# A change to a kernel

A Trainium2 kernel in Tile for eight cores. Each change is traced through the code before it is run; then its result is given, and at the end why.

## The inputs

From the reference program:

~~~python
D_MODEL = 1024
BATCH = 1
SEQ = 512
DEPTH = 1
N_MEM = 256
RMS_EPS = 1e-6
GN_EPS = 1e-5
ATT_HEADS = 8
ATT_HEAD_DIM = 64
ATT_WIDTH = ATT_HEADS * ATT_HEAD_DIM
ROT_DIM = ATT_HEAD_DIM // 4
ROPE_THETA = 500000.0
DILATED_PATTERNS = ((128, 1), (512, 4), (2048, 16))
RET_HEADS = 4
RET_HEAD_DIM = 128
RET_WIDTH = RET_HEADS * RET_HEAD_DIM
RET_CHUNK = 128
RET_ROPE_THETA = 10000.0
MIX_WIDTH = ATT_WIDTH + RET_WIDTH
IN_PROJ_WIDTH = 3 * ATT_WIDTH + 4 * RET_WIDTH
XATT_HEADS = 4
XATT_HEAD_DIM = D_MODEL // XATT_HEADS
FFN_HIDDEN = -(-(8 * D_MODEL) // (3 * 256)) * 256
kernel_name = "hymba_dilated_retention_hybrid_layer"
_drawn_inputs = setup_float32
def setup_float32(seed: int = 0) -> dict:
    key = jax.random.key(0)
    ks = jax.random.split(key, 20)
    def w(k, shape, fan_in):
        return jax.random.normal(k, shape, jnp.float32) * (fan_in ** -0.5)
    def gain(k, n):
        return 1.0 + 0.05 * jax.random.normal(k, (DEPTH, n), jnp.float32)
    return {
        "x": jax.random.normal(ks[0], (BATCH, SEQ, D_MODEL), jnp.float32),
        "mem": jax.random.normal(ks[1], (BATCH, N_MEM, D_MODEL), jnp.float32),
        "pre_mix_g": gain(ks[2], D_MODEL),
        "post_mix_g": gain(ks[3], D_MODEL),
        "w_in": w(ks[4], (DEPTH, D_MODEL, IN_PROJ_WIDTH), D_MODEL),
        "attn_gn_g": gain(ks[5], ATT_WIDTH),
        "ret_gn_g": gain(ks[6], RET_WIDTH),
        "w_out": w(ks[7], (DEPTH, MIX_WIDTH, D_MODEL), MIX_WIDTH),
        "pre_mem_g": gain(ks[8], D_MODEL),
        "post_mem_g": gain(ks[9], D_MODEL),
        "mem_norm_g": gain(ks[10], D_MODEL),
        "w_q_mem": w(ks[11], (DEPTH, D_MODEL, D_MODEL), D_MODEL),
        "w_kv_mem": w(ks[12], (DEPTH, D_MODEL, 2 * D_MODEL), D_MODEL),
        "w_o_mem": w(ks[13], (DEPTH, D_MODEL, D_MODEL), D_MODEL),
        "pre_ffn_g": gain(ks[14], D_MODEL),
        "post_ffn_g": gain(ks[15], D_MODEL),
        "w_gate_up": w(ks[16], (DEPTH, D_MODEL, 2 * FFN_HIDDEN), D_MODEL),
        "w_down": w(ks[17], (DEPTH, FFN_HIDDEN, D_MODEL), FFN_HIDDEN),
    }
def setup_float32(seed=0):
    import zlib
    import numpy as np
    out = dict(_drawn_inputs(seed))
    spreads = {}
    factors = {'ret_gn_g': 2.731}
    for name, (base, spread) in spreads.items():
        noise = np.random.default_rng([zlib.crc32(name.encode()), seed]).standard_normal(out[name].shape)
        drawn = base * np.exp(spread * noise) if base else spread * noise
        out[name] = __import__('jax').numpy.asarray(drawn.astype(out[name].dtype))
    for name, factor in factors.items():
        out[name] = (out[name] * factor).astype(out[name].dtype)
    return out
def setup_inputs():
    return {k: jnp.asarray(v).astype(jnp.bfloat16) for k, v in setup_float32(0).items()}
~~~

## The kernel

This version passes the check below.

~~~python
import math
import ml_dtypes
import numpy as np
import concourse.bass as bass
from concourse import mybir
F32 = mybir.dt.float32
BF = mybir.dt.bfloat16
AF = mybir.ActivationFunctionType
OP = mybir.AluOpType
AX = mybir.AxisListType
GROUPS = [list(range(8))]
def input_shard_spec():
    return {"w_down": (None, ("core_a", "core_b", "hbm"), None)}
def _tables():
    p = np.arange(128)
    pos = (np.arange(4)[None, :] * 128 + p[:, None]).astype(np.float64)
    ident = np.eye(128)
    causal = (p[None, :] >= p[:, None]).astype(np.float64)
    inv = 10000.0 ** (-(np.arange(0, 128, 2) / 128.0))
    ang = pos[:, :, None] * inv
    cosr = np.cos(ang).reshape(128, 256)
    sinr = np.sin(ang).reshape(128, 256)
    inva = 500000.0 ** (-(np.arange(0, 16, 2) / 16.0))
    anga = pos[:, :, None] * inva
    ca, sa = np.cos(anga), np.sin(anga)
    acos = np.repeat(np.concatenate([ca, ca], -1)[:, :, None, :], 2, axis=2).reshape(128, 128)
    asin = np.repeat(np.concatenate([-sa, sa], -1)[:, :, None, :], 2, axis=2).reshape(128, 128)
    bfa = np.concatenate([acos, asin], 1).astype(ml_dtypes.bfloat16)
    bfb = np.concatenate([causal, cosr, sinr], 1).astype(ml_dtypes.bfloat16)
    delta = 384 + p[:, None] - np.arange(512)[None, :]
    c = ((delta >= 0) & (delta <= 128)).astype(int) + ((delta >= 0) & (delta % 4 == 0)) + ((delta >= 0) & (delta % 16 == 0))
    amask = np.where(c > 0, 8.0 * np.log(np.maximum(c, 1)), -1e30).astype(np.float32)
    gam = np.zeros((4, 128, 8), np.float32)
    for h in range(4):
        lg = math.log(1.0 - 2.0 ** (-5.0 - h))
        gam[h, :, 0:4] = 4e-5 * np.exp(-2.0 * lg * pos)
        gam[h, :, 4:8] = np.exp(-lg * pos) * 128 ** -0.5
    return ident.astype(ml_dtypes.bfloat16), bfa, bfb, amask, gam
def kernel(tc, ins, outs):
    nc = tc.nc
    out = outs[0]
    V, S, G, T = nc.vector, nc.scalar, nc.gpsimd, nc.tensor
    ident_np, bfa_np, bfb_np, amask_np, gam_np = _tables()
    ident_d = nc.inline_tensor(ident_np, name="c_ident")
    bfa_d = nc.inline_tensor(bfa_np, name="c_bfa")
    bfb_d = nc.inline_tensor(bfb_np, name="c_bfb")
    amask_d = nc.inline_tensor(amask_np, name="c_amask")
    gam_d = nc.inline_tensor(gam_np, name="c_gam")
    dma = nc.sync.dma_start
    pid = nc.sync.partition_id()
    c64 = nc.sync.snap(pid * 64)
    oth64 = nc.sync.snap(((pid // 2) * 2 + 1 - pid % 2) * 64)
    hd = nc.sync.snap(pid // 2)
    c128 = nc.sync.snap(hd * 128)
    h256 = nc.sync.snap(hd * 256)
    c352 = nc.sync.snap(pid * 352)
    ET = mybir.EngineType
    with tc.sbuf_pool(name="sb", bufs=1) as sb, tc.sbuf_pool(name="wk", bufs=2) as wk, tc.psum_pool(name="ps", bufs=1) as ps:
        def B(i, shape, dt=F32):
            return ps.tile(shape, dt, tag=f"b{i}", name=f"b{i}")
        yA = sb.tile([128, 8, 64], BF, name="yA")
        GA = sb.tile([128, 8, 8, 128], BF, name="GA")
        VOA = sb.tile([128, 8, 1024], BF, name="VOA")
        hA = [sb.tile([128, 2, 8, 64], BF, name=f"hA{i}") for i in range(4)]
        RA = sb.tile([128, 8, 64], F32, name="RA")
        pA = [sb.tile([128, 8, 256], BF, name=f"pA{i}") for i in range(2)]
        oA = [sb.tile([128, 8, 256], BF, name=f"oA{i}") for i in range(2)]
        every = [yA, GA, VOA, *hA, RA, *pA, *oA]
        with tc.collective(replica_groups=GROUPS, shared_outs=[e[:] for e in every], sems=len(every)) as cc, tc.manual_schedule(engines={ET.PE, ET.Pool, ET.Activation, ET.DVE}):
            def send(i, src, **kw):
                inc = cc.remote_dma_broadcast_einops(every[i][:], src, remote_sem=cc.sems[i], **kw)
                cc.wait_inc(cc.sems[i], inc, acquire=[every[i][:]])
            grow = sb.tile([128, 128], BF, name="grow")
            grow2 = sb.tile([128, 128], BF, name="grow2")
            V.memset(grow[:], 0.0)
            V.memset(grow2[:], 0.0)
            nhalf = sb.tile([128, 8], F32, name="nhalf")
            V.memset(nhalf[:], -0.5)
            ones1 = sb.tile([1, 64], BF, name="ones1")
            V.memset(ones1[:], 1.0)
            warm = sb.tile([128, 512], BF, name="warm")
            V.memset(warm[:], 0.0)
            ident = sb.tile([128, 128], BF, name="ident")
            S.dma_start(out=ident[:], in_=ident_d[:, :])
            S.dma_start(out=grow[0:8, :], in_=ins["pre_mix_g"][0, :].rearrange("(k p) -> k p", p=128))
            x_sb = sb.tile([128, 4, 1024], BF, tag="a8", name="x_sb")
            dma(out=x_sb[:, 0, :], in_=ins["x"][0, 0:128, :])
            for t in range(1, 4):
                dma(out=x_sb[:, t, :], in_=ins["x"][0, t * 128:(t + 1) * 128, :])
            win = ins["w_in"][0].rearrange("(k p) (j c) -> p k j c", p=128, c=512)
            watt = sb.tile([128, 8, 192], BF, tag="d3", name="watt")
            for j in range(3):
                dma(out=watt[:, :, j * 64:(j + 1) * 64], in_=win[:, :, j, bass.ds(c64, 64)])
            bfa = sb.tile([128, 256], BF, name="bfa")
            dma(out=bfa[:], in_=bfa_d[:, :])
            acos = bfa[:, 0:128].rearrange("p (t j f) -> p t j f", t=4, j=2)
            asin = bfa[:, 128:256].rearrange("p (t j f) -> p t j f", t=4, j=2)
            wret = sb.tile([128, 8, 448], BF, tag="c7", name="wret")
            def load_wret(kc):
                ks = slice(kc * 4, kc * 4 + 4)
                dma(out=wret[:, ks, 0:128], in_=win[:, ks, 3, bass.ds(c128, 128)])
                dma(out=wret[:, ks, 128:256], in_=win[:, ks, 4, bass.ds(c128, 128)])
                dma(out=wret[:, ks, 256:320], in_=win[:, ks, 5, bass.ds(c64, 64)])
                dma(out=wret[:, ks, 320:384], in_=win[:, ks, 5, bass.ds(oth64, 64)])
                dma(out=wret[:, ks, 384:448], in_=win[:, ks, 6, bass.ds(c64, 64)])
            load_wret(0)
            amask = sb.tile([128, 512], F32, name="amask")
            dma(out=amask[:], in_=amask_d[:, :])
            load_wret(1)
            mem = sb.tile([128, 1024], BF, tag="e2", name="mem")
            dma(out=mem[:], in_=ins["mem"][0, bass.ds((pid % 2) * 128, 128), :])
            bfb = sb.tile([128, 640], BF, name="bfb")
            dma(out=bfb[:], in_=bfb_d[:, :])
            causal = bfb[:, 0:128]
            cosr = bfb[:, 128:384].rearrange("p (t f) -> p t f", t=4)
            sinr = bfb[:, 384:640].rearrange("p (t f) -> p t f", t=4)
            gam = sb.tile([128, 8], F32, name="gam")
            dma(out=gam[:], in_=gam_d[bass.ds(hd, 1), :, :].rearrange("o p f -> (o p) f"))
            for i, n in enumerate(["mem_norm_g", "pre_mem_g", "pre_ffn_g"]):
                dma(out=grow2[i * 8:(i + 1) * 8, :], in_=ins[n][0, :].rearrange("(k p) -> k p", p=128))
            dma(out=grow2[24:25, 0:64], in_=ins["attn_gn_g"][:, bass.ds(c64, 64)])
            dma(out=grow2[24:25, 64:128], in_=ins["ret_gn_g"][:, bass.ds(c64, 64)])
            wkv = sb.tile([128, 8, 512], BF, tag="a8", name="wkv")
            wkv_v = ins["w_kv_mem"][0].rearrange("(k p) (j c) -> p k j c", p=128, c=1024)
            for j in range(2):
                for kc in range(2):
                    ks = slice(kc * 4, kc * 4 + 4)
                    dma(out=wkv[:, ks, j * 256:(j + 1) * 256], in_=wkv_v[:, ks, j, bass.ds(h256, 256)])
            wq = sb.tile([128, 8, 256], BF, name="wq")
            wq_v = ins["w_q_mem"][0].rearrange("(k p) c -> p k c", p=128)
            for kc in range(2):
                ks = slice(kc * 4, kc * 4 + 4)
                dma(out=wq[:, ks, :], in_=wq_v[:, ks, bass.ds(h256, 256)])
            wo = sb.tile([128, 2, 1024], BF, name="wo")
            wo_v = ins["w_o_mem"][0, bass.ds(h256, 256), :].rearrange("(k p) c -> p k c", p=128)
            for k in range(2):
                dma(out=wo[:, k, :], in_=wo_v[:, k, :])
            xown = sb.tile([128, 512], BF, name="xown")
            for n in range(2):
                dma(out=xown[n * 64:(n + 1) * 64, :], in_=ins["x"][0, bass.ds(c64, 64), n * 512:(n + 1) * 512])
            prow = sb.tile([1, 3, 1024], BF, name="prow")
            for i, nme in enumerate(["post_mix_g", "post_mem_g", "post_ffn_g"]):
                dma(out=prow[:, i, :], in_=ins[nme][0:1, :])
            wout = sb.tile([128, 8, 1024], BF, name="wout")
            for rc_ in range(4):
                for b in range(2):
                    dma(out=wout[b * 64:(b + 1) * 64, rc_ * 2:rc_ * 2 + 2, :], in_=ins["w_out"][0, b * 512 + rc_ * 128:b * 512 + rc_ * 128 + 128, :].rearrange("(r p) c -> p r c", p=64))
            def rsq(ssum, n, eps, name, w=1):
                v = sb.tile([128, w], F32, name=name + "v")
                r = sb.tile([128, w], F32, name=name)
                V.tensor_scalar(v[:], ssum, 1.0 / n, eps, OP.mult, OP.add)
                G.tensor_tensor(r[:], v[:], nhalf[:, 0:w], OP.pow)
                return r, v
            def fill(n, bank):
                wps = B(bank, [128, 512])
                for _ in range(n):
                    T.matmul(wps[:], warm[:, 0:128], warm[:], start=True, stop=True)
            def gk(i, w):
                return gcol[:, i * 8:(i + 1) * 8].unsqueeze(2).to_broadcast([128, 8, w])
            fill(6, 5)
            gcol = sb.tile([128, 40], F32, name="gcol")
            ss1 = sb.tile([128, 4], F32, name="ss1")
            rstd1 = sb.tile([128, 4], F32, name="rstd1")
            xT = sb.tile([128, 8, 512], BF, tag="b8", name="xT")
            attP = [B(i, [128, 2, 256]) for i in range(2)]
            retP = [B(2 + i, [128, 512]) for i in range(3)]
            def att_proj(t):
                for k in range(8):
                    T.matmul(attP[t // 2][:, t % 2, 0:192], xT[:, k, t * 128:(t + 1) * 128], watt[:, k, :], start=(k == 0), stop=(k == 7))
            def ret_proj(t, ks):
                for k in ks:
                    T.matmul(retP[t][:, 0:448], xT[:, k, t * 128:(t + 1) * 128], wret[:, k, :], start=(k == 0), stop=(k == 7))
            c0, c1 = range(4), range(4, 8)
            gps = B(3, [128, 8], BF)
            T.transpose(gps[:], grow[0:8, :], ident[0:8, 0:8])
            V.tensor_copy(gcol[:, 0:8], gps[:])
            for t in range(4):
                junk = wk.tile([128, 1024], BF, tag="junk", name="junk")
                S.activation(junk[:], x_sb[:, t, :], AF.Square, accum_out=ss1[:, t:t + 1])
                if t == 0:
                    for hh in range(2):
                        xp = B(6 + hh, [128, 4, 128], BF)
                        for k in range(4):
                            T.transpose(xp[:, k, :], x_sb[:, 0, (hh * 4 + k) * 128:(hh * 4 + k + 1) * 128], ident[:])
                        V.tensor_tensor(xT[:, hh * 4:hh * 4 + 4, 0:128], xp[:], gcol[:, hh * 4:hh * 4 + 4].unsqueeze(2).to_broadcast([128, 4, 128]), OP.mult)
                else:
                    xp = B((6, 4, 6, 7)[t], [128, 8, 128], BF)
                    for k in range(8):
                        T.transpose(xp[:, k, :], x_sb[:, t, k * 128:(k + 1) * 128], ident[:])
                    V.tensor_tensor(xT[:, :, t * 128:(t + 1) * 128], xp[:], gk(0, 128), OP.mult)
                if t in (1, 2):
                    fill(2, 5)
                sv = wk.tile([128, 1], F32, name="sv")
                G.tensor_scalar(sv[:], ss1[:, t:t + 1], 1.0 / 1024, 1e-6, OP.mult, OP.add)
                G.tensor_tensor(rstd1[:, t:t + 1], sv[:], nhalf[:, 0:1], OP.pow)
            retP.append(B(5, [128, 512]))
            aqkv = sb.tile([128, 4, 192], BF, name="aqkv")
            for tp in range(2):
                for t in (tp * 2, tp * 2 + 1):
                    att_proj(t)
                for t in (tp * 2, tp * 2 + 1):
                    S.activation(aqkv[:, t, :], attP[tp][:, t % 2, 0:192], AF.Copy, scale=rstd1[:, t:t + 1])
            ret_proj(0, c0)
            ret_proj(1, c0)
            qk8 = aqkv[:, :, 0:128].rearrange("p t (j f) -> p t j f", j=2)
            ta = wk.tile([128, 4, 2, 16], F32, name="ta")
            tb = wk.tile([128, 4, 2, 16], F32, name="tb")
            V.tensor_tensor(ta[:], qk8[:, :, :, 0:16], acos, OP.mult)
            V.tensor_tensor(tb[:, :, :, 0:8], qk8[:, :, :, 8:16], asin[:, :, :, 0:8], OP.mult)
            V.tensor_tensor(tb[:, :, :, 8:16], qk8[:, :, :, 0:8], asin[:, :, :, 8:16], OP.mult)
            V.tensor_tensor(qk8[:, :, :, 0:16], ta[:], tb[:], OP.add)
            aTp = B(6, [128, 4, 128], BF)
            for t in range(4):
                T.transpose(aTp[:, t, :], aqkv[:, t, 0:128], ident[:])
            ret_proj(2, c0)
            ret_proj(3, range(2))
            aqT = sb.tile([64, 512], BF, name="aqT")
            akT = sb.tile([64, 512], BF, name="akT")
            V.tensor_copy(aqT[:], aTp[0:64].rearrange("p t f -> p (t f)"))
            S.copy(akT[:], aTp[64:128].rearrange("p t f -> p (t f)"))
            y_sb = sb.tile([128, 4, 128], BF, name="y_sb")
            amx = sb.tile([128, 4], F32, name="amx")
            anb = sb.tile([128, 4], F32, name="anb")
            al = sb.tile([128, 4], F32, name="al")
            aO = B(7, [128, 4, 64])
            ape, apT = {}, {}
            def att_s(t):
                n = (t + 1) * 128
                asp = B(t % 2, [128, 512])
                T.matmul(asp[:, 0:n], aqT[:, t * 128:(t + 1) * 128], akT[:, 0:n], start=True, stop=True)
                sm = wk.tile([128, 512], F32, tag="sm", name="sm")
                V.tensor_tensor_reduce(sm[:, 0:n], asp[:, 0:n], amask[:, 512 - n:512], 1.0, -3e38, OP.add, OP.max, amx[:, t:t + 1])
                V.tensor_scalar(anb[:, t:t + 1], amx[:, t:t + 1], -0.125, None, OP.mult)
                ape[t] = wk.tile([128, 512], BF, name=f"pe{t % 2}")
                S.activation(ape[t][:, 0:n], sm[:, 0:n], AF.Exp, bias=anb[:, t:t + 1], scale=0.125, accum_out=al[:, t:t + 1])
            def att_t(t0):
                n = 2 * t0 + 3
                pTp = B(6 if t0 == 0 else 1, [128, 7, 128], BF)
                pT = wk.tile([128, 7, 128], BF, name="pT")
                i = 0
                for t in (t0, t0 + 1):
                    for J in range(t + 1):
                        T.transpose(pTp[:, i, :], ape[t][:, J * 128:(J + 1) * 128], ident[:])
                        apT[t, J] = pT[:, i, :]
                        i += 1
                apT[t0] = (pT, pTp, n)
            def att_tc(t0):
                pT, pTp, n = apT[t0]
                (S.copy if t0 else V.tensor_copy)(pT[:, 0:n], pTp[:, 0:n])
            def att_o(t):
                for J in range(t + 1):
                    T.matmul(aO[:, t, :], apT[t, J], aqkv[:, J, 128:192], start=(J == 0), stop=(J == t))
            rsb = sb.tile([128, 4, 448], BF, name="rsb")
            rrot = sb.tile([128, 4, 2, 128], BF, name="rrot")
            rc = [wk.tile([128, 2, 2, 2, 64], BF, name="rc") for _ in range(2)]
            rs = [wk.tile([128, 2, 2, 2, 64], BF, name="rs") for _ in range(2)]
            def ret_ev(t):
                S.activation(rsb[:, t, :], retP[t][:, 0:448], AF.Copy, scale=rstd1[:, t:t + 1])
            def ret_rope(tp):
                t0 = tp * 2
                q4 = rsb[:, t0:t0 + 2, 0:256].rearrange("p t (a f) -> p t a f", a=4)
                cb = cosr[:, t0:t0 + 2, :].unsqueeze(2).to_broadcast([128, 2, 4, 64])
                sbc = sinr[:, t0:t0 + 2, :].unsqueeze(2).to_broadcast([128, 2, 4, 64])
                V.tensor_tensor(rc[tp][:].rearrange("p t j h f -> p t (j h) f"), q4, cb, OP.mult)
                V.tensor_tensor(rs[tp][:].rearrange("p t j h f -> p t (j h) f"), q4, sbc, OP.mult)
                rc4 = rc[tp][:].rearrange("p t j h f -> p (t j) h f")
                rs4 = rs[tp][:].rearrange("p t j h f -> p (t j) h f")
                ro = rrot[:, t0:t0 + 2].rearrange("p t j (h f) -> p (t j) h f", h=2)
                V.tensor_tensor(ro[:, :, 0, :], rc4[:, :, 0, :], rs4[:, :, 1, :], OP.subtract)
                V.tensor_tensor(ro[:, :, 1, :], rc4[:, :, 1, :], rs4[:, :, 0, :], OP.add)
            ssm = sb.tile([128, 1], F32, name="ssm")
            memn = sb.tile([128, 1024], BF, tag="f2", name="memn")
            att_s(0)
            att_s(1)
            ret_proj(3, range(2, 4))
            att_s(2)
            att_s(3)
            ret_proj(0, c1)
            gps2 = B(0, [128, 64], BF)
            T.transpose(gps2[:, 0:25], grow2[0:25, :], ident[0:25, 0:25])
            pair = sb.tile([128, 256], F32, name="pair")
            G.tensor_tensor(pair[:, 0:128].rearrange("p (a f) -> p a f", a=2), ident[:, 0:64].unsqueeze(1).to_broadcast([128, 2, 64]), ident[:, 64:128].unsqueeze(1).to_broadcast([128, 2, 64]), OP.add)
            G.tensor_tensor(pair[:, 128:256].rearrange("p (a f) -> p a f", a=4), pair[:, 0:32].unsqueeze(1).to_broadcast([128, 4, 32]), pair[:, 32:64].unsqueeze(1).to_broadcast([128, 4, 32]), OP.add)
            ret_proj(1, c1)
            ret_ev(0)
            att_t(0)
            junk = wk.tile([128, 1024], BF, tag="junk", name="junk")
            V.tensor_tensor_reduce(junk[:], mem[:], mem[:], 1.0, 0.0, OP.mult, OP.add, ssm[:])
            vm = sb.tile([128, 1], F32, name="vm")
            rstm = sb.tile([128, 1], F32, name="rstm")
            G.tensor_scalar(vm[:], ssm[:], 1.0 / 1024, 1e-6, OP.mult, OP.add)
            G.tensor_tensor(rstm[:], vm[:], nhalf[:, 0:1], OP.pow)
            att_tc(0)
            ret_ev(1)
            ret_proj(2, c1)
            ret_ev(2)
            ret_rope(0)
            V.tensor_copy(gcol[:, 8:33], gps2[:, 0:25])
            V.tensor_scalar(memn[:], mem[:], rstm[:], None, OP.mult)
            ret_proj(3, c1)
            ret_ev(3)
            rT = [B(2 + j, [128, 4, 128], BF) for j in range(2)]
            def ret_t(tp):
                for t in (tp * 2, tp * 2 + 1):
                    for j in range(2):
                        T.transpose(rT[j][:, t, :], rrot[:, t, j, :], ident[:])
            wqT = sb.tile([128, 2, 1024], BF, name="wqT")
            def wq_t(d, bank):
                wp = B(bank, [128, 8, 128], BF)
                for k in range(8):
                    T.transpose(wp[:, k, :], wq[:, k, d * 128:(d + 1) * 128], ident[:])
                return wp
            def wq_c(wp, d, hh):
                S.copy(wqT[:, d, hh * 512:(hh + 1) * 512], wp[:, hh * 4:hh * 4 + 4, :].rearrange("p k f -> p (k f)"))
            att_t(2)
            att_tc(2)
            rth = sb.tile([128, 4, 64], F32, name="rth")
            S.activation(rth[:], rsb[:, :, 384:448], AF.Tanh, scale=0.5)
            rgs = sb.tile([128, 4, 64], F32, name="rgs")
            G.tensor_tensor(rgs[:], rth[:], rsb[:, :, 384:448], OP.mult)
            G.tensor_tensor(rgs[:], rgs[:], rsb[:, :, 384:448], OP.add)
            att_o(0)
            att_o(1)
            ret_t(0)
            mTp = B(0, [128, 8, 128], BF)
            for k in range(8):
                T.transpose(mTp[:, k, :], memn[:, k * 128:(k + 1) * 128], ident[:])
            ret_rope(1)
            memT = sb.tile([128, 8, 128], BF, name="memT")
            for k in range(4):
                S.activation(memT[:, k, :], mTp[:, k, :], AF.Copy, scale=gcol[:, 8 + k:9 + k])
            att_o(2)
            att_o(3)
            asq = wk.tile([128, 4, 64], F32, name="asq")
            S.activation(asq[:], aO[:], AF.Square)
            for k in range(4, 8):
                S.activation(memT[:, k, :], mTp[:, k, :], AF.Copy, scale=gcol[:, 8 + k:9 + k])
            ret_t(1)
            rqT = sb.tile([128, 512], BF, name="rqT")
            rkT = sb.tile([128, 512], BF, name="rkT")
            V.tensor_copy(rqT[:], rT[0][:].rearrange("p t f -> p (t f)"))
            V.tensor_copy(rkT[:], rT[1][:].rearrange("p t f -> p (t f)"))
            fill(2, 4)
            ass = sb.tile([128, 4], F32, name="ass")
            V.tensor_reduce(ass[:], asq[:], AX.X, OP.add)
            al2 = sb.tile([128, 4], F32, name="al2")
            V.scalar_tensor_tensor(al2[:], al[:], 1e-6, al[:], OP.mult, OP.mult)
            av = sb.tile([128, 4], F32, name="av")
            V.scalar_tensor_tensor(av[:], ass[:], 1.0 / 64, al2[:], OP.mult, OP.add)
            ars = sb.tile([128, 4], F32, name="ars")
            G.tensor_tensor(ars[:], av[:], nhalf[:, 0:4], OP.pow)
            rST = sb.tile([128, 4, 512], BF, name="rST")
            for J, bk in enumerate((6, 1, 2, 3)):
                sp = B(bk, [128, 512])
                n = 512 - 128 * J
                T.matmul(sp[:, 0:n], rkT[:, J * 128:(J + 1) * 128], rqT[:, J * 128:512], start=True, stop=True)
                V.scalar_tensor_tensor(rST[:, J, J * 128:(J + 1) * 128], sp[:, 0:128], gam[:, 4 + J:5 + J], causal, OP.mult, OP.mult)
                if J < 3:
                    S.activation(rST[:, J, (J + 1) * 128:512], sp[:, 128:n], AF.Copy, scale=gam[:, 4 + J:5 + J])
            kvp = B(6, [128, 4, 128])
            kvT = sb.tile([128, 4, 128], BF, name="kvT")
            def kv_mm(d):
                for k in range(8):
                    T.matmul(kvp[:, d, :], wkv[:, k, d * 128:(d + 1) * 128], memT[:, k, :], start=(k == 0), stop=(k == 7))
            wp0 = wq_t(0, 0)
            V.tensor_copy(wqT[:, 0, 0:512], wp0[:, 0:4, :].rearrange("p k f -> p (k f)"))
            wq_c(wp0, 0, 1)
            rO = [B(b, [128, 2, 128]) for b in (4, 5)]
            rst = sb.tile([128, 4, 6], F32, name="rst")
            rmv = sb.tile([128, 4, 2], F32, name="rmv")
            rve = sb.tile([128, 4], F32, name="rve")
            rrs = sb.tile([128, 4], F32, name="rrs")
            rn = sb.tile([128, 4, 64], F32, name="rn")
            for tp in range(2):
                t0 = tp * 2
                for t in (t0, t0 + 1):
                    for J in range(t + 1):
                        T.matmul(rO[tp][:, t - t0, :], rST[:, J, t * 128:(t + 1) * 128], rsb[:, J, 256:384], start=(J == 0), stop=(J == t))
                kv_mm(tp)
                for t in (t0, t0 + 1):
                    V.bn_stats(rst[:, t, :], rO[tp][:, t - t0, :])
                for t in (t0, t0 + 1):
                    V.bn_aggr(rmv[:, t, :], rst[:, t, :])
                V.scalar_tensor_tensor(rve[:, t0:t0 + 2], rmv[:, t0:t0 + 2, 1], 4.0, gam[:, t0:t0 + 2], OP.mult, OP.add)
                G.tensor_tensor(rrs[:, t0:t0 + 2], rve[:, t0:t0 + 2], nhalf[:, 0:2], OP.pow)
            for t in range(4):
                V.scalar_tensor_tensor(rn[:, t, :], rO[t // 2][:, t % 2, 0:64], rmv[:, t, 0:1], rgs[:, t, :], OP.subtract, OP.mult)
            wp1 = wq_t(1, 1)
            for t in range(4):
                S.activation(y_sb[:, t, 0:64], aO[:, t, :], AF.Copy, scale=ars[:, t:t + 1])
            S.copy(kvT[:, 0:2], kvp[:, 0:2])
            wq_c(wp1, 1, 0)
            wq_c(wp1, 1, 1)
            V.tensor_tensor(y_sb[:, :, 64:128], rn[:], rrs[:].unsqueeze(2).to_broadcast([128, 4, 64]), OP.mult)
            Gm = sb.tile([128, 8, 128], BF, tag="e2", name="Gm")
            gp = [B((2, 0)[hh], [128, 4, 128]) for hh in range(2)]
            def g_mm(hh):
                for k in range(4):
                    kk = hh * 4 + k
                    for d in range(2):
                        T.matmul(gp[hh][:, k, :], wqT[:, d, kk * 128:(kk + 1) * 128], kvT[:, d, :], start=(d == 0), stop=(d == 1))
            g_mm(0)
            yTp = B(3, [128, 4, 128], BF)
            for t in range(4):
                T.transpose(yTp[:, t, :], y_sb[:, t, :], ident[:])
            g_mm(1)
            yT = sb.tile([128, 512], BF, name="yT")
            V.tensor_scalar(yT[:], yTp[:].rearrange("p t f -> p (t f)"), gcol[:, 32:33], None, OP.mult)
            send(0, yT[:].rearrange("p (s f) -> p s f", s=8), rearrange="R p S f -> S p R f")
            for k in range(4):
                S.activation(Gm[:, k, :], gp[0][:, k, :], AF.Copy, scale=gcol[:, 16 + k:17 + k])
            V.tensor_tensor(Gm[:, 4:8, :], gp[1][:], gcol[:, 20:24].unsqueeze(2).to_broadcast([128, 4, 128]), OP.mult)
            send(1, Gm[:], repeat="R p k m -> S p k R m")
            kv_mm(2)
            kv_mm(3)
            V.tensor_copy(kvT[:, 2:4], kvp[:, 2:4])
            VOm = sb.tile([128, 1024], BF, tag="f2", name="VOm")
            for hh in range(2):
                vp = B((1, 4)[hh], [128, 512])
                for d in range(2):
                    T.matmul(vp[:], kvT[:, 2 + d, :], wo[:, d, hh * 512:(hh + 1) * 512], start=(d == 0), stop=(d == 1))
                (V.tensor_copy if hh else S.copy)(VOm[:, hh * 512:(hh + 1) * 512], vp[:])
            send(2, VOm[:], repeat="R p c -> S p R c")
            def square_sum(src, w=256):
                jk = wk.tile([128, w], BF, name=f"jk{w}")
                s1 = wk.tile([128, 1], F32, name="s1")
                S.activation(jk[:], src, AF.Square, accum_out=s1[:])
                return s1
            def pair_sum(parts, bank, pr=0):
                tot = B(bank, [128, 1])
                for i, s1 in enumerate(parts):
                    T.matmul(tot[:], pair[:, pr * 128:(pr + 1) * 128], s1[:], start=(i == 0), stop=(i == len(parts) - 1))
                return tot
            def row_mm(banks, groups, lhs, rhs):
                ya = [B(b, [128, 256]) for b in banks]
                for g in groups:
                    for ch in range(2):
                        for r in g:
                            for n in range(2):
                                T.matmul(ya[ch][n * 64:(n + 1) * 64, :], lhs(r), rhs(r, n * 512 + ch * 256), start=(r == groups[0][0]), stop=(r == groups[-1][-1]))
                return ya
            def post_add(ya, i, res, nm, mid):
                tmp = wk.tile([128, 512], F32, tag="sm", name="ptmp")
                xn = sb.tile([128, 512], BF, name=nm)
                sq = [square_sum(ya[0][:])]
                V.tensor_tensor(tmp[:, 0:256], ya[0][:], gpost[:, i, 0:256], OP.mult)
                sq.append(square_sum(ya[1][:]))
                fill(2, 5)
                tot = pair_sum(sq, 6)
                mid()
                rs_, _ = rsq(tot[:], 1024, 1e-6, nm + "r")
                V.tensor_tensor(tmp[:, 256:512], ya[1][:], gpost[:, i, 256:512], OP.mult)
                for ch in range(2):
                    V.scalar_tensor_tensor(xn[:, ch * 256:(ch + 1) * 256], tmp[:, ch * 256:(ch + 1) * 256], rs_[:], res[:, ch * 256:(ch + 1) * 256], OP.mult, OP.add)
                return xn
            gpost = sb.tile([128, 2, 512], BF, name="gpost")
            gpostq = sb.tile([128, 256], BF, name="gpostq")
            def gain(i, bank):
                gq = B(bank, [128, 512])
                for n in range(2):
                    T.matmul(gq[n * 64:(n + 1) * 64, :], ones1[:], prow[:, i, n * 512:(n + 1) * 512], start=True, stop=True)
                S.copy(gpost[:, i, :], gq[:])
            gain(0, 3)
            ya = row_mm((6, 7), [list(range(8))], lambda r: yA[:, r, :], lambda r, c: wout[:, r, c:c + 256])
            gq4 = B(0, [128, 256])
            def gains():
                gain(1, 3)
                for q in range(4):
                    T.matmul(gq4[q * 32:(q + 1) * 32, :], ones1[:, 0:32], prow[:, 2, q * 256:(q + 1) * 256], start=True, stop=True, tile_position=(0, q * 32))
                fill(3, 5)
            x1 = post_add(ya, 0, xown, "x1", gains)
            wgu = sb.tile([128, 8, 2, 352], BF, name="wgu")
            V.tensor_copy(wgu[0:1, 0, 0, 0:1], x1[0:1, 0:1])
            V.tensor_copy(wgu[0:1, 4, 0, 0:1], x1[0:1, 0:1])
            wgu_v = ins["w_gate_up"][0].rearrange("(k p) (j c) -> p k j c", p=128, c=2816)
            for kc in range(2):
                ks = slice(kc * 4, kc * 4 + 4)
                for j in range(2):
                    dma(out=wgu[:, ks, j, :], in_=wgu_v[:, ks, j, bass.ds(c352, 352)])
            x1T = sb.tile([128, 4, 2, 64], BF, name="x1T")
            sq = []
            for i in range(2):
                x1Tp = B((4, 1)[i], [128, 2, 2, 64], BF)
                for c in range(2):
                    T.transpose(x1Tp[:, c].rearrange("p n f -> p (n f)"), x1[:, (i * 2 + c) * 128:(i * 2 + c + 1) * 128], ident[:])
                V.tensor_copy(x1T[:, i * 2:i * 2 + 2], x1Tp[:])
                sq.append(square_sum(x1[:, i * 256:(i + 1) * 256]))
            S.copy(gpostq[:], gq4[:])
            fill(2, 5)
            scp = [B((2, 3)[h], [128, 256]) for h in range(2)]
            korder = (0, 4, 1, 5, 2, 6, 3, 7)
            for h in range(2):
                for i, k in enumerate(korder):
                    if h == 0 and i == 6:
                        tot = pair_sum(sq, 6)
                    for hp in range(2):
                        T.matmul(scp[h][hp * 64:(hp + 1) * 64], x1T[:, k % 4, k // 4, :], GA[:, k, hp * 4 + h * 2:hp * 4 + h * 2 + 2, :].rearrange("p r m -> p (r m)"), start=(i == 0), stop=(i == 7))
            r2, _ = rsq(tot[:], 1024, 1e-6, "r2")
            r2s = sb.tile([128, 1], F32, name="r2s")
            V.tensor_scalar(r2s[:], r2[:], 1.0 / 16, None, OP.mult)
            fill(5, 5)
            cmx = sb.tile([128, 2], F32, name="cmx")
            cnb = sb.tile([128, 2], F32, name="cnb")
            cl = sb.tile([128, 2], F32, name="cl")
            crl = sb.tile([128, 2], F32, name="crl")
            cp = sb.tile([128, 2, 256], BF, name="cp")
            cT = sb.tile([128, 4, 2, 64], BF, name="cT")
            for h in range(2):
                V.tensor_reduce(cmx[:, h:h + 1], scp[h][:], AX.X, OP.max)
                V.tensor_scalar(cnb[:, h:h + 1], cmx[:, h:h + 1], r2s[:], -1.0, OP.mult, OP.mult)
                S.activation(cp[:, h, :], scp[h][:], AF.Exp, bias=cnb[:, h:h + 1], scale=r2s[:], accum_out=cl[:, h:h + 1])
            for h in range(2):
                V.reciprocal(crl[:, h:h + 1], cl[:, h:h + 1])
                V.tensor_scalar(cp[:, h, :], cp[:, h, :], crl[:, h:h + 1], None, OP.mult)
                cTp = B((1, 4)[h], [128, 2, 2, 64], BF)
                for b in range(2):
                    T.transpose(cTp[:, b].rearrange("p n f -> p (n f)"), cp[:, h, b * 128:(b + 1) * 128], ident[:])
                (V.tensor_copy if h else S.copy)(cT[:, 2 * h:2 * h + 2], cTp[:])
                if h == 0:
                    fill(2, 5)
            ya = row_mm((0, 7), [[0, 4, 1, 5], [2, 6, 3, 7]], lambda r: cT[:, r % 4, r // 4, :], lambda r, c: VOA[:, r, c:c + 256])
            x2 = post_add(ya, 1, x1, "x2", lambda: fill(6, 5))
            hT = [sb.tile([128, 2, 64], BF, name=f"hT{i}") for i in range(4)]
            sq = []
            for c in range(4):
                hTp = B((4, 1, 2, 3)[c], [128, 2, 64], BF)
                T.transpose(hTp[:].rearrange("p n f -> p (n f)"), x2[:, c * 128:(c + 1) * 128], ident[:])
                V.tensor_tensor(hT[c][:], hTp[:], gcol[:, 24 + c:32:4].unsqueeze(2).to_broadcast([128, 2, 64]), OP.mult)
                send(3 + c, hT[c][:], repeat="R p n f -> S p n R f")
                if c % 2:
                    sq.append(square_sum(x2[:, (c - 1) * 128:(c + 1) * 128]))
            fill(2, 7)
            tot = pair_sum(sq, 6)
            r3, _ = rsq(tot[:], 1024, 1e-6, "r3")
            fill(4, 7)
            x2q = [sb.tile([128, 256], BF, name=f"x2q{i}") for i in range(2)]
            for hf in range(2):
                for q in range(4):
                    dma(out=x2q[hf][q * 32:(q + 1) * 32, :], in_=x2[(q // 2) * 64 + hf * 32:(q // 2) * 64 + hf * 32 + 32, (q % 2) * 256:(q % 2) * 256 + 256])
            wd = sb.tile([128, 3, 1024], BF, tag="c7", name="wd")
            V.tensor_copy(wd[0:1, 0, 0:1], hT[3][0:1, 0, 0:1])
            V.tensor_copy(wd[0:1, 2, 0:1], hT[3][0:1, 0, 0:1])
            dma(out=wd[:, 0:2, :], in_=ins["w_down"][0, 0:256, :].rearrange("(k p) c -> p k c", p=128))
            dma(out=wd[0:96, 2, :], in_=ins["w_down"][0, 256:352, :])
            RAh = RA[:].rearrange("p r (h f) -> p h r f", h=2)
            hid = sb.tile([128, 3, 2, 8, 32], BF, tag="d3", name="hid")
            gu = [[B(ht * 2 + j, [128, 8, 2, 32]) for j in range(2)] for ht in range(3)]
            def up_mm(cs, ht):
                w = 128 if ht < 2 else 96
                for j in range(2):
                    for c in cs:
                        for n in range(2):
                            T.matmul(gu[ht][j][0:w].rearrange("p r h f -> p (r h f)"), wgu[:, n * 4 + c, j, ht * 128:ht * 128 + w], hA[c][:, n].rearrange("p r f -> p (r f)"), start=(c == 0 and n == 0), stop=(c == 3 and n == 1))
            for ht in range(3):
                up_mm((0,), ht)
            Rp = B(7, [128, 64])
            T.matmul(Rp[:], r3[0:64, :].to_broadcast([64, 128]), pair[0:64, 0:64], start=True, stop=True)
            Rm = sb.tile([128, 64], F32, name="Rm")
            V.tensor_copy(Rm[:], Rp[:])
            send(7, Rm[:], repeat="R p f -> S p R f")
            for ht in range(3):
                up_mm((1,), ht)
            for ht in range(3):
                up_mm((2, 3), ht)
                w = 128 if ht < 2 else 96
                gv, uv = [gu[ht][j][0:w].rearrange("p r h f -> p h r f") for j in range(2)]
                parts = [(0, 2)] if ht < 2 else [(0, 1), (1, 2)]
                gt = wk.tile([128, 2, 8, 32], F32, tag="junk", name="gt")
                th = wk.tile([128, 2, 8, 32], F32, tag="sm", name="th")
                gw = wk.tile([128, 2, 8, 32], F32, name="gw")
                for a, b in parts:
                    V.tensor_tensor(gt[0:w, a:b], gv[:, a:b], RAh[0:w, a:b], OP.mult)
                    S.activation(th[0:w, a:b], gt[0:w, a:b], AF.Tanh, scale=0.5)
                for a, b in parts:
                    V.tensor_tensor(gw[0:w, a:b], gt[0:w, a:b], uv[:, a:b], OP.mult)
                    V.scalar_tensor_tensor(hid[0:w, ht, a:b], th[0:w, a:b], 1.0, gw[0:w, a:b], OP.add, OP.mult)
            part_ = sb.tile([128, 2, 8, 256], BF, tag="b8", name="part")
            part = [part_[:, i] for i in range(2)]
            dps = [[B(b, [128, 2, 256]) for b in (6, 7, 0, 1)], None]
            def down_mm(hf, sp_, s2, hts):
                for ht in hts:
                    w = 128 if ht < 2 else 96
                    for q in range(4):
                        T.matmul(dps[hf][sp_][q * 32:(q + 1) * 32, s2, :], hid[0:w, ht, hf, sp_ * 2 + s2, :], wd[0:w, ht, q * 256:(q + 1) * 256], start=(ht == 0), stop=(ht == 2), tile_position=(0, q * 32))
            for sp_ in range(3):
                down_mm(0, sp_, 0, (0, 1))
            tot = B(2, [128, 2])
            eps4 = sb.tile([128, 2], F32, name="eps4")
            for hf in range(2):
                s1 = square_sum(x2q[hf][:], 256)
                T.matmul(tot[:, hf:hf + 1], pair[:, 128:256], s1[:], start=True, stop=True)
            V.tensor_scalar(eps4[:], tot[:], 4e-6 / 1024, 4e-12, OP.mult, OP.add)
            dps[1] = [B(b, [128, 2, 256]) for b in (3, 2, 4, 5)]
            for hf in range(2):
                for sp_ in range(4):
                    down_mm(hf, sp_, 0, (2,) if hf == 0 and sp_ < 3 else (0, 1, 2))
                    down_mm(hf, sp_, 1, (0, 1, 2))
                    (S.copy if sp_ % 2 == 0 else V.tensor_copy)(part[hf][:, sp_ * 2:sp_ * 2 + 2, :], dps[hf][sp_][:])
                send(8 + hf, part[hf], rearrange="R p S f -> S p R f")
            for hf in range(2):
                y4 = B(6 + hf, [128, 256])
                for r in range(8):
                    T.matmul(y4[:], ident[:], pA[hf][:, r, :], start=(r == 0), stop=(r == 7))
                s1 = square_sum(y4[:], 256)
                if hf == 0:
                    fill(2, 2)
                tot = pair_sum([s1], hf, 1)
                if hf == 0:
                    fill(3, 2)
                r4, _ = rsq(tot[:], 1024, eps4[:, hf:hf + 1], f"r4{hf}")
                tmp = wk.tile([128, 256], F32, tag="sm", name="tmp4")
                V.tensor_tensor(tmp[:], y4[:], gpostq[:], OP.mult)
                x3 = sb.tile([128, 256], BF, name=f"x3{hf}")
                V.scalar_tensor_tensor(x3[:], tmp[:], r4[:], x2q[hf][:], OP.mult, OP.add)
                send(10 + hf, x3[:], repeat="R p f -> S p R f")
                for q in range(4):
                    dma(out=out[0, :, q * 256:(q + 1) * 256].rearrange("(r h p) f -> h p r f", h=2, p=32)[hf], in_=oA[hf][q * 32:(q + 1) * 32, :, :])
~~~

## The check

Each version is built for the chip and then run in the instruction-level simulator with its race detector on. The run must end, and the outputs must be finite and agree with the reference within bounds. A version can fail by a data race, a semaphore race, a deadlock, NaN or inf, wrong values, a read of memory that it has not written, or a refusal by the build. The simulator fills memory that was never written with NaN and refuses most reads of bytes that still belong to an earlier tile. Tile gives a tile its slot at its first write; tiles of one tag take their slots in the order in which the code first writes them, while other ready work may be reordered; a deadlock over slots is found when the kernel is built.

## Change 1, to the kernel above

~~~diff
--- before.py
+++ after.py
@@ -3,6 +3,8 @@
 import numpy as np
 import concourse.bass as bass
 from concourse import mybir
+from concourse.libnrt import PhysicalAddress
+from concourse.replica_groups import get_dma_mask_from_physical, logical_to_physical_core_id
 F32 = mybir.dt.float32
 BF = mybir.dt.bfloat16
 AF = mybir.ActivationFunctionType
@@ -66,6 +68,8 @@
         pA = [sb.tile([128, 8, 256], BF, name=f"pA{i}") for i in range(2)]
         oA = [sb.tile([128, 8, 256], BF, name=f"oA{i}") for i in range(2)]
         every = [yA, GA, VOA, *hA, RA, *pA, *oA]
+        for t in oA:
+            G.memset(t[:], 0.0)
         with tc.collective(replica_groups=GROUPS, shared_outs=[e[:] for e in every], sems=len(every)) as cc, tc.manual_schedule(engines={ET.PE, ET.Pool, ET.Activation, ET.DVE}):
             def send(i, src, **kw):
                 inc = cc.remote_dma_broadcast_einops(every[i][:], src, remote_sem=cc.sems[i], **kw)
@@ -612,6 +616,13 @@
                 V.tensor_tensor(tmp[:], y4[:], gpostq[:], OP.mult)
                 x3 = sb.tile([128, 256], BF, name=f"x3{hf}")
                 V.scalar_tensor_tensor(x3[:], tmp[:], r4[:], x2q[hf][:], OP.mult, OP.add)
-                send(10 + hf, x3[:], repeat="R p f -> S p R f")
+                for arm in tc.SwitchCoreId([ET.Pool]):
+                    rank = arm.logical % 8
+                    chip = [logical_to_physical_core_id(arm.logical - rank + q, arm.node_id_4) for q in range(8)]
+                    dst = PhysicalAddress.from_phys(chip[0], node_id=arm.node_id_4)
+                    mask = [get_dma_mask_from_physical(q, chip[0]) for q in chip]
+                    cc.remote_dma(oA[hf][:, rank, :], x3[:], remote_sem=cc.sems[10 + hf], pid=dst.pnc, routing_id=dst.rid, dma_engine_mask=mask[rank])
+                    if rank == 0:
+                        cc.wait_inc(cc.sems[10 + hf], sum(bin(m).count("1") for m in mask), acquire=[oA[hf][:]])
                 for q in range(4):
                     dma(out=out[0, :, q * 256:(q + 1) * 256].rearrange("(r h p) f -> h p r f", h=2, p=32)[hf], in_=oA[hf][q * 32:(q + 1) * 32, :, :])
~~~

### Trace

1. The hunks, in order.
   - Imports: `PhysicalAddress`, `get_dma_mask_from_physical` and `logical_to_physical_core_id`. No buffer is touched.
   - `for t in oA: G.memset(t[:], 0.0)` is added before the collective opens. It covers both `oA` tiles, [128, 8, 256] BF, on the Pool engine.
   - `send(10 + hf, x3[:], repeat="R p f -> S p R f")` goes, and its `wait_inc` with it. In its place stands a switch over core ids on Pool, with one `cc.remote_dma` per arm into `oA[hf][:, rank, :]` and a `cc.wait_inc` on `cc.sems[10 + hf]` in the arm where `rank == 0`.
   - The output DMAs from `oA[hf]` keep their text. No pool tag, PSUM bank or tile shape changes.

2. The memset. Does Pool have the right to write these bytes? `oA` lies in SBUF, and the Trainium skill lists memset among Pool's operations and forbids Pool only PSUM. The tile is 8 * 256 * 2 = 4096 bytes per partition. Both `oA` tiles existed before and had slots with `bufs=1` under their own names, so no space is added. The name `t` is rebound by every later loop that uses it, and `att_proj(t)` and the other helpers take it as a parameter. Nothing is lost there.

3. Memset against remote writes. Could core 3's transfer land in core 0's `oA[0]` before core 0's memset? The memset is written before `tc.collective(... shared_outs=[e[:] for e in every] ...)`, which names `oA` among the buffers it shares. Data also orders the two ends. Core 3's `x3` for `hf = 0` is computed from `y4`, which reads `pA[0]`, which needs core 0's `send(8, ...)`. That send is issued after the whole of core 0's Pool program up to that point, long after its two memsets. The `rsq` calls run `G.tensor_tensor` on Pool, whose results feed core 0's sends, and they come behind the memsets in that engine's queue. Pool program order alone is not a fence between Q7 cores, but the collective's acquisition of the shared tile names the same bytes. No open overlap is shown.

4. The addresses in the arms. For rank 0, `chip[0]` is the physical core of the group's first member, so `dst` is the core itself and the write goes to `oA[hf][:, 0, :]`. For rank 3, `arm.logical - rank + q` with `q = 0` again gives the first member, and the slot is `oA[hf][:, 3, :]`. For rank 7 the slot is 7, the last of eight. Source and destination are both [128, 256] BF. Writers use disjoint slots, so no two senders meet in core 0. Every arm computes the same destination: the first core of the group.

5. The semaphore count. Only transfers to core 0 name `cc.sems[10 + hf]`. Core 0 expects `sum(bin(m).count("1") for m in mask)`, the bits of all eight senders' masks, and sender `rank` uses `mask[rank]` from the same list formula. If one engine in the mask posts one increment, the eight contributions meet the sum exactly, and a partial count cannot satisfy it. The builder's exact accounting of `remote_dma` is not printed. Indices 10 and 11 are distinct for the two halves, so `hf = 1` increments cannot fill the wait for `hf = 0`. On ranks 1 to 7 nobody increments either semaphore and nobody waits.

6. Can the wait hang? Core 0 waits on Pool in the `hf = 0` arm. To send its own `hf = 0` piece, each other core needs `pA[0]` from `send(8, ...)`, which core 0 issued before this loop began. None of the seven needs anything from core 0's `hf = 1` pass in order to send. Core 0's next Pool work, the `r4` power for `hf = 1`, only comes later. There is no cycle.

7. Lifetime of `x3`. The old wait was also indirect evidence that peers were done. Does a later write hit `x3` while it is being sent? Its names are `x30` and `x31` in a `bufs=1` pool, written once each. Nothing rewrites the source.

8. The reader on core 0. The DMA `in_=oA[hf][q * 32:(q + 1) * 32, :, :]` on the sync queue reads all eight slots. The wait carries `acquire=[oA[hf][:]]`, so the slots hold ranks 0 to 7 and the output of core 0 is the same as before.

9. The reader on core 3. The same DMA line lies outside the `for arm` block, so it runs on every core. Who wrote core 3's `oA[0][:, 0:8, :]`? Step 4 gives every remote write the first core as destination, so nothing arrives at core 3, and its own `x3` does not go there either. The only writer is the memset of step 2. The read is therefore legal and finite, and it stores 0.0 in every row of that half. With `hf = 1` the other rows are zero as well. Core 3's `out` is all zeros over 512 by 1024, and the same holds for ranks 1, 2 and 4 to 7.

10. Does the check see those cores? The kernel writes a full `out` on each core, and `input_shard_spec` splits only `w_down`; no line divides the output or names core 0 as its sole holder. The check says that the outputs must agree with the reference. The comparing code is not printed, so a comparison of one core alone remains possible, but the printed lines give a full output per core. The reference is `x` plus normalised terms with standard deviation near one or more, far from zero.

11. Weighing. Ordering, counts, slots and source lifetimes close, with some reliance on the unprinted accounting of `remote_dma`. The memset removes unwritten memory and NaN as outcomes on seven cores and leaves zeros there. The forecast is finite but wrong outputs on ranks 1 to 7, on every schedule. The residual chance of passing is that only core 0 is compared.

Verdict before the run: it gives wrong values (chance of passing: 30 in 100).

### Result

The version passed the check.

## Why change 1 passed

A near version read memory that it had not written, or went out of bounds:

~~~text
concourse.bass_interp.WorkerFailure: Worker process crashed during simulation: 2 (exit code 1), 4 (exit code 1), 5 (exit code 1), 6 (exit code 1), 7 (exit code 1)
Worker 2 raised RuntimeError: Attempt to read data for sbuf tensor oA0_115 (id: 16) accessed memory that's uninitialized
(The other workers' errors are in this exception's `raised`, and on stderr.)
~~~

From that version to this one:

~~~diff
--- before.py
+++ after.py
@@ -69,4 +69,6 @@
         oA = [sb.tile([128, 8, 256], BF, name=f"oA{i}") for i in range(2)]
         every = [yA, GA, VOA, *hA, RA, *pA, *oA]
+        for t in oA:
+            G.memset(t[:], 0.0)
         with tc.collective(replica_groups=GROUPS, shared_outs=[e[:] for e in every], sems=len(every)) as cc, tc.manual_schedule(engines={ET.PE, ET.Pool, ET.Activation, ET.DVE}):
             def send(i, src, **kw):
@@ -615,8 +617,8 @@
                 x3 = sb.tile([128, 256], BF, name=f"x3{hf}")
                 V.scalar_tensor_tensor(x3[:], tmp[:], r4[:], x2q[hf][:], OP.mult, OP.add)
-                for arm in tc.SwitchCoreId([ET.Pool], n=128):
+                for arm in tc.SwitchCoreId([ET.Pool]):
                     rank = arm.logical % 8
-                    chip = [logical_to_physical_core_id(arm.logical - rank + q, 0) for q in range(8)]
-                    dst = PhysicalAddress.from_phys(chip[0], node_id=0)
+                    chip = [logical_to_physical_core_id(arm.logical - rank + q, arm.node_id_4) for q in range(8)]
+                    dst = PhysicalAddress.from_phys(chip[0], node_id=arm.node_id_4)
                     mask = [get_dma_mask_from_physical(q, chip[0]) for q in chip]
                     cc.remote_dma(oA[hf][:, rank, :], x3[:], remote_sem=cc.sems[10 + hf], pid=dst.pnc, routing_id=dst.rid, dma_engine_mask=mask[rank])
~~~

The easiest place to break is the final `dma(... in_=oA[hf][q * 32:(q + 1) * 32, :, :])`. It stands outside the arms, so every core reads its own `oA`. The old `send(10 + hf, ...)` pushed all eight slots to every core. The new `cc.remote_dma` always takes its destination from `chip[0]`, so `oA` is filled remotely only on the group's first core.

The near version lacked `G.memset(t[:], 0.0)`. Worker 2 stopped on uninitialized data in `oA0_115`. Workers 2, 4, 5, 6 and 7 are listed as crashed; workers 1, 3 and 8 are not, although 3 and 8 lacked a writer by the code too. The other differing lines change the switch's arguments and the node id; `chip[0]` stays the destination, so they give the other cores no writer. The memset gives those reads an owner on every core: zeros, finite and written.

On the first core, `acquire=[oA[hf][:]]` orders the read after the announced count, and senders use disjoint `rank` slots. The memset stands before the collective that shares `oA`. The sent `x3` also depends on `pA[hf]`, a slice of which core 0 supplies much later, so the zeros cannot overwrite arrived data.

By the code, `out` on the other seven cores comes from zeros, yet the run passed. The comparison therefore likely does not use those copies. That rule is inferred from the result; no printed line states it.

The trace in hindsight. Step 9 computed the zeros correctly. Step 10 then argued from "the printed lines give a full output per core" that all copies are compared, while admitting that the comparing code is not printed. Step 11 made that assumption the forecast. The code did offer a contrary sign: a deliberate gather to `chip[0]` with a zero fill elsewhere makes sense only if the first core's output counts. It did not prove it.

Step 6 is false in "Core 0 waits on Pool": by default `cc.wait_inc` executes nothing, and later accesses to the acquired `oA[hf]` wait. Step 5's "nobody waits" on ranks 1 to 7 is also false. The reader after the join waits for the largest announced count, and the join pads the other arms up to it, so those cores do not hang. Its "nobody increments" holds only for the peers' transfers, not for that padding.

Step 7's aside that the old wait showed peers were done is unsupported: `send` acquired only the destination buffer. Its conclusion stands because `x30` and `x31` are each written once.

To carry over. When an all-core broadcast becomes a gather to one core, check that every other core still executing the reader has a local writer for those bytes, and separately establish which cores' outputs are compared before forecasting wrong values.
